# A change to a kernel

A Trainium2 kernel in raw Bass. Each change is traced through the code before it is run; then its result is given, and at the end why.

## The inputs

From the reference program:

~~~python
D_MODEL = 1024
BATCH = 1
SEQ = 256
DEPTH = 1
N_HEADS_ATTN = 8
HEAD_DIM = 64
D_ATTN = N_HEADS_ATTN * HEAD_DIM
Q_BLOCK = 128
D_SSM = D_MODEL // 2
SSM_GROUP = 16
N_SSM_GROUPS = D_SSM // SSM_GROUP
SSM_STATE = 64
DT_MIN = 1e-3
DT_MAX = 1e-1
N_EXPERT_GROUPS = 4
EXPERTS_PER_GROUP = 8
N_EXPERTS = N_EXPERT_GROUPS * EXPERTS_PER_GROUP
TOP_K = 2
D_EXPERT = D_MODEL // 4
D_IN_PROJ = 3 * D_ATTN + N_HEADS_ATTN + D_SSM + 2 * D_MODEL
EPS = 1e-6
NEG_INF = -1e30
DEPTH_2 = 2
N_MIXERS = 2
MEM_LEN = 256
MEM_HEADS = 4
MEM_WIDTH = MEM_HEADS * HEAD_DIM
MIX_WIDTH = D_MODEL - MEM_WIDTH
CONV_WIDTH = 31
MOBA_HEADS = MIX_WIDTH // HEAD_DIM
MOBA_BLOCK = 256
MOBA_TOPK = 3
Q_CHUNK = 64
N_GROUPS = 4
EXPERT_TOPK = 2
D_EXPERT_2 = 512
LN_EPS = 1e-5
DEEPNORM_ALPHA = (2 * DEPTH_2) ** 0.25
DEEPNORM_BETA = (8 * DEPTH_2) ** -0.25
N_CONV_LAYERS = (DEPTH_2 + 1) // 2
N_MOBA_LAYERS = DEPTH_2 // 2
_drawn_inputs = setup_inputs
def setup_inputs(seed=0):
    out = dict(first_inputs(seed))
    for name, value in second_inputs(seed + 1).items():
        if name != "x":
            out[name + "_2"] = value
    return out
def setup_inputs(seed=0):
    import zlib
    import numpy as np
    out = dict(_drawn_inputs(seed))
    spreads = {}
    factors = {'norm_mix_g': 3.116,
     'q_norm_g': 8.0,
     'k_norm_g': 5.363,
     'ssm_A_re': 64.0,
     'ssm_B_re': 3.074,
     'ssm_C_re': 2.871,
     'b_router_group': 12.714,
     'b_router_expert': 14.719,
     'conv_dw_b_2': 5.36,
     'conv_ln_g_2': 74.06,
     'conv_ln_b_2': 71.112,
     'b_rg_2': 7.703,
     'b_re_2': 21.683,
     'norm_ffn_g': 3.304}
    for name, (base, spread) in spreads.items():
        noise = np.random.default_rng([zlib.crc32(name.encode()), seed]).standard_normal(out[name].shape)
        drawn = base * np.exp(spread * noise) if base else spread * noise
        out[name] = __import__('jax').numpy.asarray(drawn.astype(out[name].dtype))
    for name, factor in factors.items():
        out[name] = (out[name] * factor).astype(out[name].dtype)
    return out
~~~

## The kernel

This version passes the check below. Parts that the changes do not touch are left out, as marked.

~~~python
from contextlib import ExitStack
import numpy as np
import concourse.bass as bass
from concourse import mybir
ALU = mybir.AluOpType
ACT = mybir.ActivationFunctionType
AX = mybir.AxisListType
F32 = mybir.dt.float32
I32 = mybir.dt.int32
P = 128
D = 1024
KD = D // P
# ... lines 13 to 18 left out
GROUP = {"e1": 4, "e2": 2, "e3": 2}
# ... lines 20 to 24 left out
NIDS = T + CAPS["e2"]
# ... lines 26 to 34 left out
MIX = 768
# ... lines 36 to 64 left out
FIRST_LOADS = {"e1": (0, 1, 2, 3, 4, 5, 6, 7, 8, 9, 10, 11), "e2": (3, 4, 5, 0, 2, 1), "e3": (1, 2, 3, 4, 0, 5)}
# ... lines 66 to 69 left out
def _build(ctx, nc, ins, out):
# ... lines 71 to 81 left out
    x_sb = sb("x_sb", [P, TH, D])
# ... lines 83 to 89 left out
    before = sb("before", [P, P])
# ... lines 91 to 93 left out
    vec = sb("vec", [P, NVEC])
    rows = sb("rows", [P, 2, D])
    head_sel = rows[:, 0, :].rearrange("p (h t) -> p h t", h=8)
# ... lines 97 to 117 left out
    h_tok = at(0, TH, D)
# ... lines 119 to 134 left out
    P_buf = rows[:, :, :].rearrange("p a (b t) -> p (a b) t", b=4)
# ... lines 136 to 153 left out
    xh = at(0, TH, D)
    S = at(2048, 2, TH, P)
# ... lines 156 to 164 left out
    og = at(6400, D)
# ... lines 166 to 172 left out
    junk = at(12288, D)
    w_memk = xT
    w_memv = at(10880, KD, 256)
    gain = rows[:, 0, :]
    mem_tok = at(9216, TH, D)
# ... lines 178 to 185 left out
    half_ms = small[:, 6:10]
    table_junk = small[:, 13:14]
    ln_r = small[:, 4:6]
    ln_off = small[:, 10:12]
# ... lines 190 to 199 left out
    bn2 = small[:, 152:156].rearrange("p (a b) -> p a b", a=2)
# ... lines 201 to 203 left out
    square_junk = at(14336, D)
    qk_sq = at(13312, TH, 1024)
    tiles = {"e1": (S, Sw, SwT, xg, sg, hT),
             "e2": (at(12288, 1, TH, P), at(12800, 2, TH, P), at(13312, T), at(4096, 2, KD, P), at(13568, 512), at(14080, 4, P))}
    tiles["e3"] = tiles["e2"]
    rest = (og, tiles["e2"][3][:, 1, :, :].rearrange("p k c -> p (k c)"))
# ... lines 210 to 223 left out
    psum = ctx.enter_context(nc.psum_tensor("psum", [P, 8, 512], F32))
# ... lines 225 to 252 left out
        for th in range(TH):
            use2(w, th)
    use2("f")
    for th in range(TH):
        use2("v", th)
    for w in ("qT", "kT"):
        for th in range(TH):
# ... lines 260 to 296 left out
    plan_moe("e2")
    before_moe["e2"] = list(uses)
    plan_turn("x3T", 4)
    use2("qm3")
    for th in range(TH):
# ... lines 302 to 307 left out
    for th in range(TH):
# ... lines 309 to 352 left out
        moe_loads[e], moe_used[e], moe_after[e] = list(loads), list(moe_uses), list(holder)
        holder = [None] * NSLOT
        for s in range(ROWS_SLOT + 1):
            if s == ROWS_SLOT:
                n = 0 if part else 4
            elif part:
                n = 8 if s // 2 in (0, EXTRA_SLOT // 2) else 16
            else:
                n = 4 if s == 6 else 8 * (s < EXTRA_SLOT)
            loads[s] += n
            moe_uses[s] += n
    def load_chunk(sp, c):
        s, _, prior = where[c]
        if isinstance(prior, str):
            full(sp, *last_use[prior])
        else:
            for half in range(2):
                if prior[half]:
                    sp.wait_ge(used[2 * s + half], prior[half] + SEED)
        sp.dma_start(ring[:, s, :], ins["stream"][CHUNKS.index(c)]).then_inc(loaded[2 * s], 16)
    def chunk(pe, c, inner):
        s, before_, _ = where[c]
        pe.wait_ge(loaded[2 * s], 16 * (before_ + 1))
        return ring[:, s, :].rearrange("p (k n) -> p k n", n=inner)
    def moe_slots(e, u):
        if e == "e1":
            return [((6, ROWS_SLOT)[u], 1, 0)] + [(hs, 2, u) for hs in (7, 8, 9, 10, 11, 0, 1, 4, 5, 2, 3)]
        return [((0, EXTRA_SLOT)[u], 1, 0)] + [(2 * w, 2, u) for w in range(1, 6)]
    def moe_view(e, hs):
        if hs == ROWS_SLOT:
            return rows[:, :, :].rearrange("p r d -> p (r d)")
        return ring[:, hs // 2, (hs % 2) * 2048:(hs % 2) * 2048 + (2 if e == "e1" else 4) * 1024]
    def last_half(e, u, w):
        hs, per, at_u = moe_slots(e, u)[w]
        return hs + (e != "e1"), per, at_u
    def half_view(hs):
        return ring[:, hs // 2, (hs % 2) * 2048:(hs % 2 + 1) * 2048]
    def moe_steps(e):
        return [e + n for n in ("_sel", "_gd", "_d21", "_split") + (() if e == "e1" else ("_rest0", "_rest1", "_parts")) + ("_items",) + (("_tap_col",) if e == "e1" else ())]
    def normed(ln, e):
        return [ln + "_var0", e + "_tok0", ln + "_var1", e + "_tok1a", e + "_tok"]
    milestones = {
        "vec": ["x_ms0", "h_tok0", "x_ms1", "h_tok1", "ssm_adt", "ssm_angle", "ssm_powers2", "ssm_state0",
# ... lines 396 to 405 stand in the diff
    def finish(eng, who, name):
        assert milestones[who][said[who]] == name, (name, milestones[who][said[who]])
        said[who] += 1
        eng.sem_inc(finished[who], 1)
    def after(eng, who, name):
        eng.wait_ge(finished[who], milestones[who].index(name) + 1)
    per_step = {"S": 2, "gathA": 1, "gathB": 1, "xgA": 1, "xgB": 1, "silu": 1, "h": 1, "T": 1, "hT": 1, "Sw": 1, "SwT": 1,
                "down": 1, "outA": 1, "outB": 1, "scattered0": 1, "scattered": 1}
    ahead = ("S", "gathA", "gathB", "xgA", "xgB")
    def before_layer(e, name):
        return sum(per_step[name] * (STEPS[x] + (name in ahead)) for x in GROUP if x < e)
    SEED = 1
    def moe_wait(eng, e, name, value):
        eng.wait_ge(flag("moe_" + name), value + (before_layer(e, name) + SEED))
    heads_before = {"at1": 0, "at2": 8, "at3m": 12, "at3": 16}
    def attn_wait(eng, name, what, value):
        per_unit = 1 if what == "logits" else 2
        eng.wait_ge(flag("attn_" + what), per_unit * (value + heads_before[name]))
    def attention_unit(n, causal):
        return n // 2, n % 2, (P if causal and n % 2 == 0 else T)
    OVF_PE = 5
    OVF_VEC = {e: 2 * x + 7 for e, x in GROUP.items()}
    block = ctx.enter_context(nc.Block())
    small_sem = flag("constants_loaded")
    NSMALL = 2
    @block.sync
    def _(sp):
        for th in range(TH):
            sp.dma_start(x_sb[:, th, :], ins["x"][th * P:(th + 1) * P, :]).then_inc(flag(f"x_loaded{th}"), 16)
        sp.dma_start(vec[:, :], ins["vec"]).then_inc(flag("vec_loaded"), 16)
        first = ins["stream"][CHUNKS.index("u")]
        sp.dma_start(ring[:, where["u"][0], 0:SLOT // 2], first[:, 0:SLOT // 2]).then_inc(flag("u_first_rows"), 16)
        sp.dma_start(ring[:, where["u"][0], SLOT // 2:SLOT], first[:, SLOT // 2:SLOT]).then_inc(loaded[2 * where["u"][0]], 16)
        for jj in range(4):
            r = slice(32 * jj, 32 * jj + 32)
            for c_ in range(2):
                own = ins["b_blk"][c_].rearrange("p (q j) s -> p q j s", q=NQ)[r, :, jj, :]
                sp.dma_start(b_rows[r, c_, :, :], own).then_inc(flag("b_loaded"), 16)
        sp.dma_start(wf[:, :, :], ins["wf"]).then_inc(small_sem, 16)
        sp.dma_start(brow[:, :], ins["brow"].partition_broadcast(P)).then_inc(small_sem, 16)
        sp.dma_start(wr[:, :, :], ins["wr"][0]).then_inc(flag("router_w"), 16)
        for c in STREAM[0][1:]:
            load_chunk(sp, c)
        for part, e in enumerate(("e1", "e2", "e3")):
# ... lines 450 to 519 left out
        for th, name in enumerate(("x_final0", "x_final")):
            after(sp, "vec", name)
            sp.dma_start(out[th * P:(th + 1) * P, :], x_sb[:, th, :]).then_inc(flag("stored"), 16)
        sp.wait_ge(flag("stored"), 32)
    @block.gpsimd
    def _(po):
        made = flag("pool_made")
        n = [0]
        def step(ins_):
            n[0] += 1
            ins_.then_inc(made, 1)
            po.wait_ge(made, n[0])
        step(po.memset(ident[:, :], 0.0))
        step(po.affine_select(out=ident[:, :], in_=ident[:, :], compare_op=ALU.not_equal, fill=1.0, base=0,
                              pattern=[[-1, P]], channel_multiplier=1))
        finish(po, "pool", "ident")
        step(po.memset(rows[:, 0, :], 1.0))
# ... lines 537 to 541 left out
        finish(po, "pool", "c_zeros")
# ... lines 543 to 549 left out
        step(po.affine_select(out=before[:, :], in_=before[:, :], compare_op=ALU.is_gt, fill=0.0, base=0,
                              pattern=[[1, P]], channel_multiplier=-1))
# ... lines 552 to 560 left out
        finish(po, "pool", "masks")
        step(po.tensor_scalar(alpha_id[:, :], ident[:, :], ALPHA, None, ALU.mult))
        finish(po, "pool", "alpha_id")
        step(po.memset(no_sum[:, :], 0.0))
        finish(po, "pool", "no_sum")
# ... lines 566 to 570 left out
        for k in range(POOL_LEVELS):
# ... lines 572 to 579 left out
            step(po.tensor_tensor(pw[:, 0, :, Lk:2 * Lk], t1, t2, ALU.subtract))
# ... lines 581 to 583 left out
        finish(po, "pool", "powers_low")
# ... lines 585 to 588 left out
        finish(po, "pool", "tap_id")
# ... lines 590 to 596 left out
        finish(po, "pool", "tap_w")
        po.wait_ge(flag("moe_sum_ready"), 1)
        for a in spans:
            for cols in (slice(0, PAD), slice(SPAN - STACK, SPAN)):
                step(po.memset(a[:, :, cols], 0.0))
        finish(po, "pool", "spans")
    @block.tensor
    def _(pe):
# ... lines 605 to 609 left out
        for e in ("e1", "e2", "e3"):
# ... lines 611 to 625 left out
        def to_T(w, cols, name, rhs, K=KD):
            b = open_bank(pe, *name)
            for n, c in enumerate(cols):
# ... lines 629 to 632 left out
        def to_tok(w, c0, c1, name, th, lhs, k0=0, K=KD, start=True, stop=True, close=True):
# ... lines 634 to 682 left out
        def to_T_steps(w, cols, name, rhs, K=KD, at_once=1):
            b = open_bank(pe, *name)
            for n, c in enumerate(cols):
                for k in range(K):
                    last = mm(psum[:, b, n * T:(n + 1) * T], w[:, k, c * P:(c + 1) * P], rhs[:, k, :],
                              start=(k == 0), stop=(k == K - 1))
                    if (n, k) == (len(cols) - 1, K - 1):
# ... lines 690 to 694 left out
        def residual(name, chunks, lhs, e, tok):
            w = [chunk(pe, c, D) for c in chunks]
            for n in range(4):
                th, hf = n // 2, n % 2
# ... lines 699 to 705 left out
                to_tok(w[0], hf * 512, hf * 512 + 512, (name, n), th, lhs, 0, 4, True, False, False)
                if n == 0:
                    pe.wait_ge(flag("mixed"), 4)
                to_tok(w[1], hf * 512, hf * 512 + 512, (name, n), th, lhs, 4, 4, False, True, True)
# ... lines 710 to 713 left out
        def moe(e, tok):
# ... lines 715 to 734 left out
            for b in range(4):
                pe.wait_ge(bank_free[b], before_moe[e][b])
                mm(psum[:, b, :], (ident if e == "e1" else alpha_id)[:, :], x_sb[:, b // 2, b % 2 * 512:(b % 2 + 1) * 512],
# ... lines 738 to 758 left out
            def gather_parts(par, half):
# ... lines 760 to 762 left out
                for k in range(4):
                    cols = slice((4 * half + k) * P, (4 * half + k + 1) * P)
                    for n in range(3):
                        for th in range(TH):
                            last = mm(psum[:, (4, 7)[half], k * P:(k + 1) * P], parts[n][th][:, cols], S_half[:, par, th, :],
                                      start=(n == 0 and th == 0), stop=(n == 2 and th == TH - 1))
                last.then_inc(flag(("moe_gathA", "moe_gathB")[half]), 1)
            if e == "e2":
# ... lines 771 to 776 left out
            if e == "e2":
# ... lines 778 to 789 left out
            def step_(u, i, keys=False, values=False):
# ... lines 791 to 855 left out
                wv = [views[2 * X + x].rearrange("p (k n) -> p k n", n=D) for x in range(X)]
                for fs, half in ([(range(F), 0), (range(F), 1)] if e == "e1" else
# ... lines 858 to 863 left out
                    for f in fs:
                        for n in blocks:
# ... lines 866 to 870 left out
                            else:
                                w = ring_flat[:, bass.ds(chosen + (4 * SLOT + f * D + half * 512), 512)]
# ... lines 873 to 899 left out
            with pe.If(n > 0):
                with pe.Fori(0, n) as k_:
# ... lines 902 to 925 left out
                    wv = [moe_view(e, moe_slots(e, 0)[2 * X + x][0]).rearrange("p (k n) -> p k n", n=D) for x in range(X)]
# ... lines 927 to 941 left out
            if e == "e2":
                idle_products(4, 5)
        after(pe, "pool", "ident")
        for th in range(TH):
# ... lines 946 to 1016 left out
        for th in range(TH):
# ... lines 1018 to 1031 left out
        def glu_and_ssm():
# ... lines 1033 to 1040 left out
            for n in range(4):
                yield from to_T_steps(chunk(pe, "ps", D), (2 * n, 2 * n + 1), ("ps", n), y_ssm, 4, 2)
# ... lines 1043 to 1051 left out
        w = chunk(pe, "pa", D)
# ... lines 1053 to 1056 left out
        turn_to_T("x2T", x_sb)
# ... lines 1058 to 1098 left out
        w = [chunk(pe, c, D) for c in ("w2o0", "w2o1")]
        for ks in (range(MT, KD), range(MT)):
            for n in range(4):
                th, hf = n // 2, n % 2
                if ks[0] == 0 and n == 3:
                    first_tokens("e2", x_sb)
                b = open_bank(pe, "res2", n) if ks[0] else plan[("res2", n)][0]
                for k in ks:
                    if ks[0] == 0 and n == 0:
                        pe.wait_ge(flag("conv_out"), k + 1)
                    last = mm(psum[:, b, :], yT[:, k, th * P:(th + 1) * P], w[k // 4][:, k % 4, hf * 512:(hf + 1) * 512],
# ... lines 1110 to 1112 left out
        moe("e2", x_sb)
        turn_to_T("x3T", x_sb)
# ... lines 1115 to 1117 left out
        for th in range(TH):
# ... lines 1119 to 1133 left out
        for th in range(TH):
# ... lines 1135 to 1138 left out
        for th in range(TH):
            evacuated(pe, "mv0", th)
            evacuated(pe, "mv1", th)
        w3o = [chunk(pe, c, D) for c in ("w3o0", "w3o1")]
        def project_out(n, k, started):
            th, hf = n // 2, n % 2
            b = plan[("res3", n)][0] if started else open_bank(pe, "res3", n)
            return mm(psum[:, b, :], yT[:, k, th * P:(th + 1) * P], w3o[k // 4][:, k % 4, hf * 512:(hf + 1) * 512],
# ... lines 1147 to 1171 left out
        first_tokens("e3", x_sb)
        moe("e3", x_sb)
    @block.scalar
    def _(ac):
# ... lines 1176 to 1178 left out
        def step(ins_):
            n_chain[0] += 1
            ins_.then_inc(chain, 1)
            ac.wait_ge(chain, n_chain[0])
        def copy_out(name, dst, src):
            read_out(act(dst, src, ACT.Copy), *name)
        def attention(name, heads, out_T, hooks={}):
# ... lines 1186 to 1188 left out
            for n in range(heads + LAG + 1):
                if n in hooks:
                    hooks[n]()
                if n < heads:
                    p, th, W = attention_unit(n, causal)
                    attn_wait(ac, name, "logits", n + 1)
                    for j in range(2):
                        k = buf(n) + j
                        act(P_buf[:, k, 0:W], P_buf[:, k, 0:W], ACT.Exp, bias=nmax[:, k:k + 1],
                            accum_out=psums[:, k:k + 1]).then_inc(flag("attn_exp"), 1)
# ... lines 1199 to 1207 left out
        def moe(e):
# ... lines 1209 to 1216 left out
            finish(ac, "act", e + "_ge")
            after(ac, "vec", e + "_d21")
            step(act(r_p2, r_d21, ACT.Exp))
            finish(ac, "act", e + "_p2")
            if e != "e1":
                for th in range(TH):
                    step(act(parts[0][th], x_sb[:, th, :], ACT.Copy))
                finish(ac, "act", e + "_hi")
            if e != "e3":
                ac.dma_start(wr[:, :, :], ins["wr"][int(e[1])]).then_inc(flag("router_w"), 16)
            if e == "e1":
# ... lines 1228 to 1230 left out
                ac.dma_start(gain_rows[:, :], ins["rows"][3:5, :].rearrange("r (k p) -> (r k) p", p=P)).then_inc(flag("gain_rows"), 16)
            if e == "e2":
                ac.wait_ge(flag("gain_turned"), 1)
                step(act(gain_T[:, :, :].rearrange("p r k -> p (r k)"), psum[:, 5, 0:2 * KD], ACT.Copy))
                finish(ac, "act", "gain_T")
            moe_wait(ac, e, "gathA", 1)
            gathered(0)
            if e != "e1":
                for th in range(TH):
                    after(ac, "vec", e + f"_rest{th}")
                    step(act(parts[1][th], rest[th], ACT.Copy))
                    finish(ac, "act", e + f"_mid{th}")
# ... lines 1243 to 1271 left out
        step(act(table_junk, ident[:, 0:1], ACT.Sqrt))
        for th in range(TH):
            ac.wait_ge(flag(f"x_loaded{th}"), 16)
            step(act(square_junk, x_sb[:, th, :], ACT.Square, accum_out=rms_ms[:, th:th + 1]))
            finish(ac, "act", f"x_sq{th}")
            after(ac, "vec", f"x_ms{th}")
            step(act(rms_r[:, th:th + 1], rms_r[:, th:th + 1], ACT.Sqrt))
            finish(ac, "act", f"x_rms{th}")
# ... lines 1280 to 1285 left out
        finish(ac, "act", "ssm_dt")
        after(ac, "vec", "ssm_adt")
        step(act(s_mag, s_adt, ACT.Exp))
        finish(ac, "act", "ssm_mag")
        after(ac, "vec", "ssm_angle")
        step(act(e_tab[:, 0, :, :].rearrange("p c j -> p (c j)"), s_ang, ACT.Sin))
        finish(ac, "act", "ssm_sin")
# ... lines 1293 to 1295 left out
        for w, c0 in (("q", 0), ("k", 512)):
            for th in range(TH):
                src = full(ac, w, th)
                act(qk_tok[:, th, c0:c0 + 512], src, ACT.Copy)
                read_out(act(qk_sq[:, th, c0:c0 + 512], src, ACT.Square), w, th)
        step(act(q_gain, V("qg"), ACT.Copy, scale=HD ** -0.5))
        after(ac, "vec", "qk_ms")
        step(act(qk_r, qk_r, ACT.Sqrt))
        finish(ac, "act", "qk_rms")
        after(ac, "vec", "f_abs")
        step(act(f_e, f_abs, ACT.Exp, scale=-1.0))
        step(act(f_l, f_e, ACT.Ln, bias=1.0))
        finish(ac, "act", "f_ln")
        for th in range(TH):
            src = full(ac, "v", th)
            copy_out(("v", th), v_tok[:, th, :], src)
        for th in range(TH):
            src = full(ac, "qT", th).rearrange("p (j t) -> p j t", j=4)
            copy = act(qT1[:, :, th * P:(th + 1) * P], src, ACT.Copy, scale=q_gain)
            read_out(copy, "qT", th)
        for th in range(TH):
            src = full(ac, "kT", th).rearrange("p (j t) -> p j t", j=4)
            copy = act(kT1[:, :, th * P:(th + 1) * P], src, ACT.Copy, scale=V("kg"))
# ... lines 1319 to 1334 left out
        ac.dma_start(gain, ins["rows"][0:1, :].partition_broadcast(P)).then_inc(flag("gain_loaded"), 16)
        ac.dma_start(mem_tok, ins["mem"].rearrange("(h p) d -> p h d", p=P)).then_inc(flag("mem_loaded"), 16)
        for th in range(TH):
            for hf in range(2):
                n = 2 * th + hf
                after(ac, "vec", f"x1_{n}")
                step(act(junk[:, 0:512], x_sb[:, th, hf * 512:(hf + 1) * 512], ACT.Square, accum_out=half_ms[:, n:n + 1]))
            finish(ac, "act", f"x1_sq{th}")
            after(ac, "vec", f"x1_ms{th}")
            step(act(rms_r[:, th:th + 1], rms_r[:, th:th + 1], ACT.Sqrt, scale=1.0 / D))
            finish(ac, "act", f"x1_rms{th}")
            take_T("e1xT", (2 * th + 1,))
        moe("e1")
        def load_rows(a):
            for r in range(2):
                ac.dma_start(rows[:, r, :], ins["rows"][a + r:a + r + 1, :].partition_broadcast(P)).then_inc(flag(f"rows{a}"), 16)
        after(ac, "vec", "e1_sum")
        for th in range(TH):
            if th:
                after(ac, "vec", "e1_sum1")
            step(act(x_sb[:, th, 512:D], psum[:, 2 * th + 1, :], ACT.Copy))
            finish(ac, "act", f"x2_{th}")
# ... lines 1357 to 1364 left out
        def conv_gate(n):
            full(ac, "conv", n)
            step(act(gatez[:, n, :], psum[:, plan[("conv", n)][0], T:2 * T], ACT.Sigmoid))
            finish(ac, "act", f"conv_gate{n}")
# ... lines 1369 to 1375 left out
        for n in range(VEC_TILES, MT, 2):
            src = full(ac, "depthwise", n)
            for x in range(2):
                last = act(conv[:, n + x, :], src[:, x * T:(x + 1) * T], ACT.Identity, bias=V("dw_b")[:, n + x:n + x + 1])
            read_out(last, "depthwise", n)
        load_rows(1)
        for n in range(0, MT, 2):
            after(ac, "vec", f"conv_off{n}")
            act(sq[:, n:n + 2, :], conv[:, n:n + 2, :], ACT.Square).then_inc(flag("conv_sq"), 1)
        after(ac, "vec", "conv_var")
        step(act(stat[:, 1, :], stat[:, 1, :], ACT.Sqrt))
        finish(ac, "act", "conv_std")
        for n in range(MT):
            ac.wait_ge(flag("conv_norm"), n + 1)
            act(yT[:, n, :], conv[:, n, :], ACT.Silu, bias=V("ln_b")[:, n:n + 1], scale=V("ln_g")[:, n:n + 1]).then_inc(flag("conv_out"), 1)
        def layer_norm(name, e=None):
            for th in range(TH):
                after(ac, "vec", name + f"_var{th}")
                step(act(ln_r[:, th:th + 1], ln_r[:, th:th + 1], ACT.Sqrt))
                finish(ac, "act", name + f"_std{th}")
                if e:
                    take_T(e + "xT", (2 * th + 1,))
                if name == "ln22":
                    after(ac, "vec", f"ln22_off{th}")
                    step(act(x_sb[:, th, 512:D], psum[:, 2 * th + 1, :], ACT.Identity, bias=ln_off[:, th:th + 1], scale=ln_r[:, th:th + 1]))
                    finish(ac, "act", f"x3_{th}")
        layer_norm("ln21", "e2")
        after(ac, "vec", "e2_tok")
        load_rows(3)
        moe("e2")
        layer_norm("ln22")
        for n in (1, 3):
            src = full(ac, "x3T", n).rearrange("p (k t) -> p k t", k=4)
            for k in range(4):
                last = act(xT[:, 4 + k, (n // 2) * P:(n // 2 + 1) * P], src[:, k, :], ACT.Identity,
                           bias=gain_T[:, 1, 4 + k:5 + k], scale=gain_T[:, 0, 4 + k:5 + k])
            read_out(last, "x3T", n)
        for th in range(TH):
            src = full(ac, "mv1", th)
            copy_out(("mv1", th), v3[:, th, 512:768], src[:, 0:256])
        attention("at3m", 4, yT[:, MT:KD, :])
        for n in range(3):
            src = full(ac, "mk", n)
            copy_out(("mk", n), kT3[:, 2 * n:2 * n + 2, :], src.rearrange("p (a t) -> p a t", a=2))
        for th in range(TH):
            src = full(ac, "mv0", th)
            copy_out(("mv0", th), v3[:, th, 0:512], src)
        attention("at3", 12, yT[:, 0:MT, :])
        load_rows(5)
        layer_norm("ln31", "e3")
# ... lines 1426 to 1432 stand in the diff
        n_chain = [0]
        tt, ts, stt = ve.tensor_tensor, ve.tensor_scalar, ve.scalar_tensor_tensor
        def step(ins_):
            n_chain[0] += 1
            ins_.then_inc(chain, 1)
            ve.wait_ge(chain, n_chain[0])
        def counted(ins_):
            n_chain[0] += 1
            ins_.then_inc(chain, 1)
            return n_chain[0]
        def tell(name):
            finish(ve, "vec", name)
        def over(a, *shape):
            while len(a.shape) < len(shape):
                a = a.unsqueeze(len(a.shape))
            return a.broadcast_to(list(shape))
        def rows_over(a, n):
            return a.unsqueeze(1).broadcast_to([P, n, a.shape[1]])
        def take_T(name, scale=None, which=range(4)):
            for n in which:
                th, kk = n // 2, n % 2
                if kk and name not in ("hT", "memT"):
                    continue
                src = full(ve, name, n).rearrange("p (k t) -> p k t", k=4)
                dst = (memT if name == "memT" else xT)[:, 4 * kk:4 * kk + 4, th * P:(th + 1) * P]
                if scale is None:
                    read_out(ve.tensor_copy(dst, src), name, n)
                else:
                    read_out(tt(dst, src, over(scale[:, 4 * kk:4 * kk + 4], P, 4, P), ALU.mult), name, n)
        def attention(name, heads, op, scalar, causal, hooks={}):
            nbuf, buf = buffers(name)
            for n in range(heads + 1):
                if n in hooks:
                    hooks[n]()
                if n < heads:
                    p, th, W = attention_unit(n, causal)
                    for j in range(2):
                        full(ve, name, "score", n, j)
                    b, k = plan[(name, "score", n, 0)][0], buf(n)
                    if n >= nbuf:
                        full(ve, name, "pt", n - nbuf)
                    dst, src = P_buf[:, k:k + 2, 0:W], psum[:, b:b + 2, 0:W]
                    if name == "at1":
                        for j in range(2):
                            read_out(stt(out=dst[:, j, :], in0=src[:, j, :], scalar=scalar(2 * p + j, th), in1=mask[:, th, 0:W],
                                         op0=op, op1=ALU.add), name, "score", n, j)
                    else:
                        if causal:
                            ins_ = stt(out=dst, in0=src, scalar=scalar(2 * p, th), in1=rows_over(mask[:, th, 0:W], 2), op0=op, op1=ALU.add)
                        else:
                            ins_ = ts(dst, src, scalar(2 * p, th), None, op)
# ... lines 1484 to 1495 left out
                if m >= 0:
                    Wm = attention_unit(m, causal)[2]
                    ve.wait_ge(chain, inverted)
                    for j in range(2):
                        ts(P_buf[:, km + j, 0:Wm], P_buf[:, km + j, 0:Wm], precip[:, km + j:km + j + 1], None, ALU.mult).then_inc(flag("attn_probs"), 1)
        def stats(n, src=None):
            th, hf = n // 2, n % 2
            step(ve.bn_stats(bn6[:, th, hf, :], x_sb[:, th, hf * 512:(hf + 1) * 512] if src is None else src))
        def add_half(name, n, alpha):
            th, hf = n // 2, n % 2
            src = full(ve, name, n)
            dst = x_sb[:, th, hf * 512:(hf + 1) * 512]
            read_out(stt(out=dst, in0=dst, scalar=alpha, in1=src, op0=ALU.mult, op1=ALU.add), name, n)
            evacuated(ve, name, n)
        def variance(name, th):
            step(ve.bn_aggr(bn2[:, th, :], bn6[:, th, :, :]))
            step(ts(ln_r[:, th:th + 1], bn2[:, th, 1:2], 1e-5, None, ALU.add))
            tell(name + f"_var{th}")
        def scaled(name, a, th):
            after(ve, "act", name + f"_std{th}")
            step(ve.reciprocal(ln_r[:, th:th + 1], ln_r[:, th:th + 1]))
        def centred(a, th, cols):
            xh_ = x_sb[:, th, cols]
            step(stt(out=xh_, in0=xh_, scalar=bn2[:, th, 0:1], in1=rows[:, 0, cols], op0=ALU.subtract, op1=ALU.mult))
        def shifted(th, cols):
            xh_ = x_sb[:, th, cols]
            step(stt(out=xh_, in0=xh_, scalar=ln_r[:, th:th + 1], in1=rows[:, 1, cols], op0=ALU.mult, op1=ALU.add))
        whole, halves = slice(0, D), (slice(0, D // 2), slice(D // 2, D))
        def residual_norm(name, ln, a, e):
            ve.wait_ge(flag(f"rows{a}"), 32)
            for th in range(TH):
                for hf in range(2):
                    add_half(name, 2 * th + hf, ALPHA)
                    stats(2 * th + hf)
                    if th and hf == 0:
                        take_T(e + "xT", None, (0,))
                variance(ln, th)
                if th == 0:
                    centred(a, th, whole)
                    scaled(ln, a, th)
                    shifted(th, whole)
                    tell(e + "_tok0")
                else:
                    for cols in halves:
                        centred(a, th, cols)
                    scaled(ln, a, th)
                    for cols, name_ in zip(halves, ("_tok1a", "_tok")):
                        shifted(th, cols)
                        tell(e + name_)
            take_T(e + "xT", None, (2,))
        def residual_rms():
            for th in range(TH):
                for hf in range(2):
                    add_half("res1", 2 * th + hf, 1.0)
                    tell(f"x1_{2 * th + hf}")
                    if th and hf == 0:
                        take_T("e1xT", None, (0,))
                after(ve, "act", f"x1_sq{th}")
                r_ = rms_r[:, th:th + 1]
                step(ts(r_, half_ms[:, 2 * th:2 * th + 1], half_ms[:, 2 * th + 1:2 * th + 2], 1e-6 * D, ALU.add, ALU.add))
                tell(f"x1_ms{th}")
                if th == 0:
                    ve.wait_ge(flag("gain_loaded"), 16)
                after(ve, "act", f"x1_rms{th}")
                step(ve.reciprocal(r_, r_))
                for cols, name_ in zip(halves, ("_tok1a", "_tok") if th else (None, "_tok0")):
                    step(stt(out=xh[:, th, cols], in0=x_sb[:, th, cols], scalar=r_, in1=gain[:, cols], op0=ALU.mult, op1=ALU.mult))
                    if name_:
                        tell("e1" + name_)
            take_T("e1xT", None, (2,))
        def sum_ready(e):
            moe_wait(ve, e, "scattered0", STEPS[e])
# ... lines 1568 to 1574 stand in the diff
                stats(n, psum[:, n, :])
            if which[-1] % 2:
                variance(name, which[-1] // 2)
        def split_pairs():
            cnt, caps = (a.rearrange("p (j x) -> p x j", x=2) for a in (r_cnt, r_caps))
            half = float(2 * BLOCK)
            step(ts(r_big, cnt[:, 0, :], half, None, ALU.is_gt))
            step(stt(out=r_big, in0=cnt[:, 1, :], scalar=float(BLOCK), in1=r_big, op0=ALU.is_le, op1=ALU.mult))
            counted(ts(r_choice, r_big, -float(SLOT), float(SLOT), ALU.mult, ALU.add))
            for x in range(2):
                n = counted(ts(caps[:, x, :], r_big, float(BLOCK) * (1, -1)[x], half, ALU.mult, ALU.add))
            ve.wait_ge(chain, n)
            step(ve.tensor_copy(split[:, 0, :], r_choice))
        def moe(e):
            S, Sw, SwT, xg, sg, hT = tiles[e]
            F = 2 if e == "e1" else 4
            FW = F * P
            X, CAP, OV, EXTRA = GROUP[e], CAPS[e], OVF_VEC[e], PASSES[e]
            last = STEPS[e] // 2 - 1
            n_e = int(e[1]) - 1
            counted(ve.memset(wcomb, 0.0))
            step(ve.memset(rank, -1.0))
            ve.wait_ge(small_sem, 16 * NSMALL)
            src = full(ve, e + "logits")[:, 0:TH * NR].rearrange("p (h n) -> p h n", h=TH)
            read_out(tt(r_L, src, rows_over(brow[:, 8 + n_e * NR:8 + (n_e + 1) * NR], TH), ALU.add), e + "logits")
            evacuated(ve, e + "logits")
            step(ve.tensor_reduce(r_gmax, r_L[:, :, 0:NG], AX.X, ALU.max))
            def first_max(x, top, eq, onehot, within, n):
                flat = lambda a: a.rearrange("p h n -> p (h n)")
                step(tt(eq, x, over(top, P, TH, n), ALU.is_equal))
                step(ve.tensor_tensor_scan(flat(onehot), flat(within[:, :, :]), flat(eq), 0.0, ALU.mult, ALU.add))
                step(stt(out=onehot, in0=onehot, scalar=1.0, in1=eq, op0=ALU.is_equal, op1=ALU.mult))
            first_max(r_L[:, :, 0:NG], r_gmax, r_geq, r_goh, group_in, NG)
            step(ts(r_pen, r_goh, -1.0, 1e30, ALU.add, ALU.mult))
            step(tt(r_EL.rearrange("p h (g x) -> p h g x", g=NG), r_L[:, :, NG:NR].rearrange("p h (g x) -> p h g x", g=NG),
                    over(r_pen, P, TH, NG, EPG), ALU.add))
            step(ve.tensor_reduce(r_m1, r_EL, AX.X, ALU.max))
            first_max(r_EL, r_m1, r_eq, r_oh1, expert_in, NE)
            step(stt(out=r_EL, in0=r_oh1, scalar=-3e38, in1=r_EL, op0=ALU.mult, op1=ALU.add))
            step(ve.tensor_reduce(r_m2, r_EL, AX.X, ALU.max))
            first_max(r_EL, r_m2, r_eq, r_oh2, expert_in, NE)
            step(tt(sel, r_oh1, r_oh2, ALU.add))
            tell(e + "_sel")
            step(tt(r_gd, r_L[:, :, 0:NG], over(r_gmax, P, TH, NG), ALU.subtract))
            tell(e + "_gd")
            step(tt(r_d21, r_m2, r_m1, ALU.subtract))
            tell(e + "_d21")
            step(ts(r_pen2, sel, -1.0, 1000.0, ALU.add, ALU.mult))
# ... lines 1623 to 1629 left out
            tell(e + "_split")
# ... lines 1631 to 1634 left out
            if e != "e1":
                step(tt(r_t, own, rows_over(r_caps, TH), ALU.is_ge))
                step(stt(out=slot[:, :, 0:NE], in0=r_t, scalar=float(T), in1=own, op0=ALU.mult, op1=ALU.add))
# ... lines 1638 to 1666 left out
            step(ts(r_rd, r_p2, 1.0, None, ALU.add))
# ... lines 1668 to 1676 left out
            def thirds():
                step(ts(r_big, r_choice, 1.0 - NSLOT, float(NSLOT * SLOT), ALU.mult, ALU.add))
                step(ve.tensor_copy(split[:, 1, :], r_big))
                after(ve, "act", e + "_hi")
                for th in range(TH):
                    step(tt(rest[th], x_sb[:, th, :], parts[0][th], ALU.subtract))
                    tell(e + f"_rest{th}")
                for th in range(TH):
                    after(ve, "act", e + f"_mid{th}")
                    step(tt(parts[2][th], rest[th], parts[1][th], ALU.subtract))
                tell(e + "_parts")
# ... lines 1688 to 1709 left out
            step(tt(r_cnt, r_cnt, r_caps, ALU.subtract))
# ... lines 1711 to 1715 left out
            step(ts(r_extra, r_extra, float(CAP), None, ALU.mult))
            step(tt(r_extra[:, 0:NE - 1], r_extra[:, 0:NE - 1], r_caps[:, 1:NE], ALU.subtract))
# ... lines 1718 to 1720 left out
            step(stt(out=first_slot, in0=col_id[:, 0:I], scalar=float(CAP), in1=first_slot, op0=ALU.mult, op1=ALU.subtract))
            step(ts(first_slot, first_slot, r_caps[:, 0:1], -float(T), ALU.add, ALU.add))
            step(tt(there, r_pos[:, NE - 1:NE].broadcast_to([P, I]), col_id[:, 0:I], ALU.is_gt))
            step(tt(first_slot, first_slot, there, ALU.mult))
            step(ts(first_slot, first_slot, float(T), None, ALU.add))
# ... lines 1726 to 1732 left out
            tell(e + "_items")
            if e == "e1":
# ... lines 1735 to 1741 left out
                tell("e1_tap_col")
# ... lines 1743 to 1778 left out
        for th in range(TH):
            r_ = rms_r[:, th:th + 1]
            after(ve, "act", f"x_sq{th}")
            step(ts(r_, rms_ms[:, th:th + 1], 1.0 / D, 1e-6, ALU.mult, ALU.add))
            tell(f"x_ms{th}")
            after(ve, "act", f"x_rms{th}")
            step(ve.reciprocal(r_, r_))
            step(ts(h_tok[:, th, :], x_sb[:, th, :], r_, None, ALU.mult))
            tell(f"h_tok{th}")
# ... lines 1788 to 1792 left out
        tell("ssm_adt")
        step(tt(s_th, V("a_im"), s_dt, ALU.mult))
        take_T("hT", V("mix_g"), (2, 3))
        step(ts(sc(6), s_th, 1.0 / (2 * np.pi), ROUND, ALU.mult, ALU.add))
        step(ts(sc(6), sc(6), -ROUND, None, ALU.add))
        step(stt(out=sc(7), in0=sc(6), scalar=-TWO_PI_HI, in1=s_th, op0=ALU.mult, op1=ALU.add))
        step(stt(out=sc(7), in0=sc(6), scalar=-TWO_PI_LO, in1=sc(7), op0=ALU.mult, op1=ALU.add))
        step(ts(sc(5), sc(7), SIN_MAX, -SIN_MAX, ALU.min, ALU.max))
        step(stt(out=sc(6), in0=sc(5), scalar=-1.0, in1=sc(5), op0=ALU.mult, op1=ALU.min))
        step(ts(sc(4), sc(6), np.pi / 2, None, ALU.add))
        tell("ssm_angle")
        after(ve, "act", "ssm_sin")
        for k in range(LEVELS):
            counted(tt(sc(6), e_pow(k, 0), e_pow(k, 0), ALU.mult))
            n = counted(tt(sc(7), e_pow(k, 1), e_pow(k, 1), ALU.mult))
            counted(stt(out=e_pow(k + 1, 1), in0=e_pow(k, 0), scalar=2.0, in1=e_pow(k, 1), op0=ALU.mult, op1=ALU.mult))
            ve.wait_ge(chain, n)
            step(tt(e_pow(k + 1, 0), sc(6), sc(7), ALU.subtract))
        tell("ssm_powers2")
        are, aim = V("a_re"), V("a_im")
        step(tt(sc(6), s_mag, e_pow(0, 0), ALU.mult))
        step(ts(sc(6), sc(6), -1.0, None, ALU.add))
# ... lines 1815 to 1825 left out
        step(tt(sc(10), sc(10), sc(11), ALU.subtract))
# ... lines 1827 to 1831 left out
        for c_ in range(2):
            step(tt(t1, cr, (fr_, fi_)[c_], ALU.mult))
            step(tt(t2, ci, (fi_, fr_)[c_], ALU.mult))
            step(tt(t1, t1, t2, (ALU.subtract, ALU.add)[c_]))
            if c_:
                step(ts(t1, t1, -1.0, None, ALU.mult))
# ... lines 1838 to 1842 left out
        for k in range(POOL_LEVELS, LEVELS):
# ... lines 1844 to 1853 left out
            counted(tt(powers[:, 0, :, Lk:2 * Lk], p1, p2, ALU.subtract))
# ... lines 1855 to 1857 left out
        def ssm_states(q):
# ... lines 1859 to 1864 left out
            for half in range(2):
# ... lines 1866 to 1875 left out
                step(tt(w_[:, 1, :, :], tmp[:, 1, :, :], zs[:, 1, :, :], ALU.subtract))
# ... lines 1877 to 1889 left out
                counted(tt(w_[:, 0, :, :], tmp[:, 0, :, :], w_[:, 0, :, :], ALU.subtract))
                ve.wait_ge(chain, n1)
                step(tt(w_[:, 1, :, :], tmp[:, 1, :, :], w_[:, 1, :, :], ALU.add))
                tell(f"ssm_state{2 * q + half}")
                if half == 0:
# ... lines 1895 to 1898 left out
                    step(tt(carry[:, 0, :], carry[:, 2, :], carry[:, 3, :], ALU.subtract))
# ... lines 1900 to 1902 left out
        def ssm_skip(q):
            src = full(ve, "y", q)
            read_out(stt(out=yg[:, q, :], in0=uT[:, q, :], scalar=V("d_skip")[:, q:q + 1], in1=src[:, 0:T],
# ... lines 1906 to 1910 left out
        for th in range(TH):
            step(ve.tensor_reduce(qk_r[:, th * 16:(th + 1) * 16], qk_sq[:, th, :].rearrange("p (h d) -> p h d", h=16), AX.X, ALU.add))
        step(ts(qk_r, qk_r, 1.0 / HD, 1e-6, ALU.mult, ALU.add))
        tell("qk_ms")
# ... lines 1915 to 1917 left out
        step(stt(out=f_abs, in0=f_raw, scalar=-1.0, in1=f_raw, op0=ALU.mult, op1=ALU.max))
        tell("f_abs")
        after(ve, "act", "qk_rms")
        step(ve.reciprocal(qk_r, qk_r))
        for th in range(TH):
            v3_ = qk_tok[:, th, :].rearrange("p (h d) -> p h d", h=16)
            step(tt(v3_, v3_, over(qk_r[:, th * 16:(th + 1) * 16], P, 16, HD), ALU.mult))
        tell("qk_tok")
        after(ve, "act", "f_ln")
        step(stt(out=f_log, in0=f_raw, scalar=0.0, in1=f_l, op0=ALU.min, op1=ALU.subtract))
        after(ve, "pool", "masks")
        step(ve.tensor_tensor_scan(f_sum, ones_row[0:8, :], f_log, 0.0, ALU.mult, ALU.add))
        for j in range(2):
            step(ts(nF[j * HD:j * HD + 8, :], f_sum, -1.0, None, ALU.mult))
        tell("logf")
# ... lines 1933 to 1940 left out
        def ssm_gated():
# ... lines 1942 to 1944 left out
            tell("y_ssm")
# ... lines 1946 to 1967 left out
        for th in range(TH):
            if th:
                rest_ready("e1")
            step(ve.tensor_copy(x_sb[:, th, 0:512], psum[:, 2 * th, :]))
            tell(f"x2_{th}")
# ... lines 1973 to 1978 left out
        def glu_in(n):
# ... lines 1980 to 1983 left out
            tell(f"glu_in{n}")
# ... lines 1985 to 1993 left out
        for k in range(TAPS):
# ... lines 1995 to 1997 left out
            for n in range(VEC_TILES):
                w = dw[:, n * TAPS + k:n * TAPS + k + 1]
                if k:
                    ve.wait_ge(tap, VEC_TILES * (k - 1) + n + 1)
                    stt(out=conv[:, n, :], in0=hpad[:, n, k:k + T], scalar=w, in1=conv[:, n, :], op0=ALU.mult, op1=ALU.add).then_inc(tap, 1)
                else:
                    ts(conv[:, n, :], hpad[:, n, 0:T], w, V("dw_b")[:, n:n + 1], ALU.mult, ALU.add).then_inc(tap, 1)
        attention("at2", 4, ALU.mult, lambda h, th: HD ** -0.5, False)
        ve.wait_ge(tap, VEC_TILES * TAPS)
        tell("conv_done")
        src = full(ve, "mean")
        read_out(ts(stat[:, 0, :], src[:, 0:T], 1.0 / MIX, None, ALU.mult), "mean")
        evacuated(ve, "mean")
        for n in range(0, MT, 2):
            step(tt(conv[:, n:n + 2, :], conv[:, n:n + 2, :], rows_over(stat[:, 0, :], 2), ALU.subtract))
            tell(f"conv_off{n}")
        src = full(ve, "var")
        read_out(ts(stat[:, 1, :], src[:, 0:T], 1.0 / MIX, 1e-5, ALU.mult, ALU.add), "var")
        evacuated(ve, "var")
        tell("conv_var")
        after(ve, "act", "conv_std")
        step(ve.reciprocal(stat[:, 1, :], stat[:, 1, :]))
        for n in range(MT):
            tt(conv[:, n, :], conv[:, n, :], stat[:, 1, :], ALU.mult).then_inc(flag("conv_norm"), 1)
        residual_norm("res2", "ln21", 1, "e2")
        moe("e2")
        sum_ready("e2")
        sum_stats("ln22", 0, 1)
        rest_ready("e2")
        sum_stats("ln22", 2)
        for th in range(TH):
            if th:
                sum_stats("ln22", 3)
            scaled("ln22", 3, th)
            step(ts(ln_off[:, th:th + 1], bn2[:, th, 0:1], ln_r[:, th:th + 1], -1.0, ALU.mult, ALU.mult))
            tell(f"ln22_off{th}")
            step(ts(x_sb[:, th, 0:512], psum[:, 2 * th, :], ln_r[:, th:th + 1], ln_off[:, th:th + 1], ALU.mult, ALU.add))
            tell(f"x3_{th}")
        after(ve, "act", "gain_T")
        for n in (0, 2):
            src = full(ve, "x3T", n).rearrange("p (k t) -> p k t", k=4)
            for k in range(4):
                last = ts(xT[:, k, (n // 2) * P:(n // 2 + 1) * P], src[:, k, :], gain_T[:, 0, k:k + 1], gain_T[:, 1, k:k + 1], ALU.mult, ALU.add)
            read_out(last, "x3T", n)
        src = full(ve, "qm3").rearrange("p (a t) -> p a t", a=2)
        read_out(ve.tensor_copy(qT3m, src), "qm3")
        def take_queries(n):
            src = full(ve, "mq", n).rearrange("p (a t) -> p a t", a=2)
            read_out(ve.tensor_copy(qT3[:, 2 * n:2 * n + 2, :], src), "mq", n)
        for n in (1, 3):
            full(ve, "x3T", n)
        ve.wait_ge(flag("rows3"), 32)
        for r, op in enumerate((ALU.mult, ALU.add)):
            for th in range(TH):
                last = counted(tt(x_sb[:, th, :], x_sb[:, th, :], rows[:, r, :], op))
            ve.wait_ge(chain, last)
        take_queries(0)
        attention("at3m", 4, ALU.mult, lambda h, th: HD ** -0.5, False)
        take_queries(1)
        take_queries(2)
        attention("at3", 12, ALU.mult, lambda h, th: HD ** -0.5, True)
        residual_norm("res3", "ln31", 5, "e3")
        moe("e3")
        sum_ready("e3")
# ... lines 2062 to 2072 stand in the diff
def _tiles(w, c0, c1, slot=True):
    w = w[:, c0:c1]
    k = w.shape[0] // P
    w = w.reshape(k, P, c1 - c0).transpose(1, 0, 2)
    if k * (c1 - c0) < SLOT:
        out = np.zeros((P, SLOT), np.float32)
        if k == KD:
            out.reshape(P, KD, 512)[:, :, :c1 - c0] = w
        else:
            out[:, :k * (c1 - c0)] = w.reshape(P, -1)
        return out
    return w.reshape(P, -1)
def _experts(w):
    e, r, c = w.shape
    return np.ascontiguousarray(w.reshape(e, r // P, P, c).transpose(0, 2, 1, 3).reshape(e, P, (r // P) * c))
def _layout(a):
    w_in = a["w_in"][0]
    chunks = {"u": _tiles(w_in, 1544, 2056), "q": _tiles(w_in, 0, 512), "k": _tiles(w_in, 512, 1024),
              "v": _tiles(w_in, 1024, 1536), "glu": _tiles(a["w_glu"][0], 0, 512),
              "pa": _tiles(a["w_proj_attn"][0], 0, D), "ps": _tiles(a["w_proj_ssm"][0], 0, D),
              "memkv": _tiles(a["w_mem_kv_2"], 0, 512)}
    for n in range(4):
        chunks[f"g{n}"] = _tiles(w_in, 2056 + 512 * n, 2568 + 512 * n)
    for name, w in (("wo", a["w_out"][0]), ("w2o", a["w_o_2"][0]), ("w3o", a["w_o_2"][1])):
        for n in range(2):
            chunks[f"{name}{n}"] = _tiles(w[512 * n:512 * (n + 1)], 0, D)
    cw = a["conv_w_in_2"][0]
    for n in range(3):
        cols = [cw[:, c + P * (2 * n + m):c + P * (2 * n + m + 1)] for m in range(2) for c in (0, MIX)]
        chunks[f"c{n}"] = _tiles(np.concatenate(cols, 1), 0, 512)
    chunks["c3"] = _tiles(cw, 2 * MIX, 2 * MIX + 256)
    mw = a["moba_w_in_2"][0]
    for n in range(5):
        chunks[f"m{n}"] = _tiles(mw, 512 * n, 512 * (n + 1))
    out = {"stream": np.stack([chunks[c] for c in CHUNKS])}
    by_part = lambda v: v.reshape(-1, P).T
    state = lambda v: v.reshape(NJ, 2 * HD).T
    cmat = lambda c: c.transpose(0, 2, 1).reshape(NJ, P, 16).transpose(1, 0, 2).reshape(P, NJ * 16)
    ldt = np.repeat(a["ssm_log_dt"][0][:, None], HD, axis=1)
    parts = {"mix_g": by_part(a["norm_mix_g"][0]), "qg": np.tile(a["q_norm_g"][0], 2)[:, None],
             "kg": np.tile(a["k_norm_g"][0], 2)[:, None], "a_re": state(a["ssm_A_re"][0]), "a_im": state(a["ssm_A_im"][0]),
             "log_dt": state(ldt), "d_skip": by_part(a["ssm_D"][0]), "dw_b": by_part(a["conv_dw_b_2"][0]),
# ... lines 2115 to 2132 left out
    rows = [a["norm_ffn_g"][0]]
    for n in range(2):
        rows += [a["ln1_g_2"][n], a["ln1_b_2"][n], a["ln2_g_2"][n], a["ln2_b_2"][n]]
    out["rows"] = np.stack(rows)
    out["x"] = a["x"][0]
    out["mem"] = a["mem_2"][0]
    for e, (g, u, d) in (("e1", (a["w_expert_gate"][0], a["w_expert_up"][0], a["w_expert_down"][0])),
                         ("e2", tuple(a[n][0].reshape(NE, *a[n].shape[3:]) for n in ("w_gate_2", "w_up_2", "w_down_2"))),
# ... lines 2141 to 2143 left out
def kernel(**inputs):
# ... lines 2145 to 2149 left out
    out = nc.dram_tensor("out_x", (T, D), F32, kind="ExternalOutput").ap()
    build(nc, named, out)
    r = _run(nc, [{f"in_{n}": v for n, v in arrays.items()}], core_ids=[0])
    return r.results[0]["out_x"].reshape(1, T, D)
~~~

## The check

Each version is built for the chip and then run in the instruction-level simulator with its race detector on. The run must end, and the outputs must be finite and agree with the reference within bounds. A version can fail by a data race, a semaphore race, a deadlock, NaN or inf, wrong values, a read of memory that it has not written, or a refusal by the build. The simulator fills memory that was never written with NaN and refuses most reads of bytes that still belong to an earlier tile.

## Change 1, to the kernel above

~~~diff
--- before.py
+++ after.py
@@ -396,10 +396,10 @@
                 "ssm_state1", "qk_ms", "f_abs", "qk_tok", "logf"] + [f"ssm_state{n}" for n in range(2, 2 * NQ)] + ["y_ssm", "x1_0", "x1_1", "x1_ms0", "e1_tok0", "x1_2", "x1_3", "x1_ms1", "e1_tok1a", "e1_tok"] + moe_steps("e1")
         + ["e1_sum", "x2_0", "e1_sum1", "x2_1"] + [f"glu_in{n}" for n in range(MT)] + ["conv_done", "conv_off0", "conv_off2", "conv_off4", "conv_var"]
         + normed("ln21", "e2") + moe_steps("e2") + ["e2_sum", "ln22_var0", "ln22_off0", "x3_0", "ln22_var1", "ln22_off1", "x3_1"] + normed("ln31", "e3") + moe_steps("e3")
-        + ["e3_sum", "ln32_var0", "x_final0", "ln32_var1", "x_final"],
+        + ["e3_sum", "ln32_var0", "e3_sum1", "x_final0", "ln32_var1", "x_final"],
         "act": ["x_sq0", "x_rms0", "x_sq1", "x_rms1", "ssm_dt", "ssm_mag", "ssm_sin", "qk_rms", "f_ln", "x1_sq0", "x1_rms0", "x1_sq1", "x1_rms1", "e1_ge", "e1_p2", "x2_0", "x2_1"]
         + [f"conv_gate{n}" for n in range(MT)] + ["conv_std", "ln21_std0", "ln21_std1", "e2_ge", "e2_p2", "e2_hi", "gain_T", "e2_mid0", "e2_mid1", "ln22_std0", "x3_0", "ln22_std1", "x3_1",
-                                                  "ln31_std0", "ln31_std1", "e3_ge", "e3_p2", "e3_hi", "e3_mid0", "e3_mid1", "ln32_std0", "ln32_std1"],
+                                                  "ln31_std0", "ln31_std1", "e3_ge", "e3_p2", "e3_hi", "e3_mid0", "e3_mid1", "ln32_std0", "ln32_mean1", "ln32_sq1", "ln32_std1"],
         "pool": ["ident", "c_zeros", "masks", "alpha_id", "no_sum", "powers_low", "tap_id", "tap_w", "spans"]}
     finished = {who: flag(who + "_finished") for who in milestones}
     said = {who: 0 for who in milestones}
@@ -1426,7 +1426,21 @@
         after(ac, "vec", "e3_tok")
         load_rows(7)
         moe("e3")
-        layer_norm("ln32")
+        after(ac, "vec", "ln32_var0")
+        step(act(ln_r[:, 0:1], ln_r[:, 0:1], ACT.Sqrt))
+        finish(ac, "act", "ln32_std0")
+        after(ac, "vec", "e3_sum1")
+        for hf in range(2):
+            step(act(junk[:, 0:512], psum[:, 2 + hf, :], ACT.Identity, accum_out=half_ms[:, hf:hf + 1]))
+        step(act(half_ms[:, 0:1], half_ms[:, 0:1], ACT.Identity, scale=-1.0 / D))
+        step(act(ln_off[:, 1:2], half_ms[:, 1:2], ACT.Identity, scale=-1.0 / D, bias=half_ms[:, 0:1]))
+        finish(ac, "act", "ln32_mean1")
+        for hf in range(2):
+            step(act(junk[:, 0:512], psum[:, 2 + hf, :], ACT.Square, bias=ln_off[:, 1:2], accum_out=half_ms[:, 2 + hf:3 + hf]))
+        finish(ac, "act", "ln32_sq1")
+        after(ac, "vec", "ln32_var1")
+        step(act(ln_r[:, 1:2], ln_r[:, 1:2], ACT.Sqrt, scale=1.0 / D))
+        finish(ac, "act", "ln32_std1")
     @block.vector
     def _(ve):
         chain = flag("vec_chain")
@@ -1568,7 +1582,7 @@
             tell(e + "_sum")
         def rest_ready(e):
             moe_wait(ve, e, "scattered", STEPS[e])
-            if e == "e1":
+            if e != "e2":
                 tell(e + "_sum1")
         def sum_stats(name, *which):
             for n in which:
@@ -2062,11 +2076,17 @@
         ve.wait_ge(flag("rows7"), 32)
         for th in range(TH):
             if th:
+                after(ve, "act", "ln32_mean1")
+            else:
+                sum_stats("ln32", 0, 1)
                 rest_ready("e3")
-            sum_stats("ln32", 2 * th, 2 * th + 1)
             for hf, cols in enumerate(halves):
-                step(stt(out=x_sb[:, th, cols], in0=psum[:, 2 * th + hf, :], scalar=bn2[:, th, 0:1], in1=rows[:, 0, cols],
-                         op0=ALU.subtract, op1=ALU.mult))
+                step(stt(out=x_sb[:, th, cols], in0=psum[:, 2 * th + hf, :], scalar=ln_off[:, 1:2] if th else bn2[:, 0, 0:1], in1=rows[:, 0, cols],
+                         op0=ALU.add if th else ALU.subtract, op1=ALU.mult))
+                if th and hf == 0:
+                    after(ve, "act", "ln32_sq1")
+                    step(ts(ln_r[:, 1:2], half_ms[:, 2:3], half_ms[:, 3:4], 1e-5 * D, ALU.add, ALU.add))
+                    tell("ln32_var1")
             scaled("ln32", 7, th)
             shifted(th, whole)
             tell(("x_final0", "x_final")[th])
~~~

### Trace

1. The hunks, in order.
 - Milestones: `"e3_sum1"` enters the vec list between `"ln32_var0"` and `"x_final0"`. `"ln32_mean1"` and `"ln32_sq1"` enter the act list between `"ln32_std0"` and `"ln32_std1"`.
 - Scalar: `layer_norm("ln32")` is replaced by explicit code. It touches `ln_r`, `ln_off[:, 1:2]`, `half_ms` columns 0 to 3, `junk[:, 0:512]` and PSUM banks 2 and 3.
 - `rest_ready`: it now also tells `e3_sum1` for e3.
 - Vector tail: `sum_stats` covers only banks 0 and 1. For th=1 the statistics come from Scalar, and banks 2 and 3 are read by `stt`.

2. Do the milestone orders match the code?
 - Vector says `e3_sum` in `sum_ready`. `sum_stats("ln32", 0, 1)` ends with `which[-1] % 2` = 1, so `variance(name, 0)` tells `ln32_var0`. `rest_ready("e3")` tells `e3_sum1`, and `tell` gives `x_final0`. At th=1, hf=0 comes `ln32_var1`, then `x_final`. This is the new list.
 - Scalar says std0, mean1, sq1, std1, also as listed.
 - For e1 `e != "e2"` still holds and for e2 it does not, so the earlier layers keep their tells. The assert in `finish` is met.

3. Is there a wait cycle?
 - Scalar waits for var0, then e3_sum1. Vector reaches both before its first wait on Scalar, which is std0 in `scaled("ln32", 7, 0)`.
 - Vector then waits for mean1, which needs only e3_sum1, and for sq1, which needs only Scalar's own chain.
 - Scalar waits for var1, told before Vector waits for std1. No cycle is found.

4. Is the arithmetic right?
 - The two Identity passes put the sums of banks 2 and 3 in `half_ms[:, 0:1]` and `[:, 1:2]`.
 - The next step makes column 0 equal to -s0/1024. `ln_off[:, 1:2]` = -s1/1024 + column 0 = -mean.
 - `ACT.Square` with this bias sums (x-mean)² into columns 2 and 3; `2 + hf:3 + hf` gives 2:3 and 3:4.
 - Vector adds them with `1e-5 * D`, and Sqrt with `scale=1.0 / D` yields sqrt(var + 1e-5). `scaled` takes the reciprocal.
 - The `stt` with `ALU.add` of -mean equals the old subtraction. `shifted` is unchanged. The values agree with a layer norm.

5. Are the new operands legal?
 - Scalar reads PSUM and writes fp32 SBUF. A bias as a `[P, 1]` operand and an accumulator output are forms that the Trainium skill's ScalarE page gives.
 - `ts` takes one `[P, 1]` scalar and one immediate, as in `x1_ms`.
 - Each `stt` has one PSUM tensor input and one SBUF tensor, within the one-PSUM-input rule. Nothing is refused here.

6. Does `junk` hit live data? `junk = at(12288, D)`, so its first 512 columns are 12288 to 12799. The e3 tile set puts S at `at(12288, 1, TH, P)`, 256 columns, and the next tile starts at 12800.
 - Scalar writes junk only after `e3_sum1`, which Vector tells after `moe_wait(ve, e, "scattered", STEPS[e])`. TensorE completes matmuls in program order, so gathers that read S before the last scatter are finished.
 - Vector's own writes of S precede its tell. The lines of the overflow path are partly left out; nothing printed puts an S access after this point.

7. Do the small columns race?
 - `ln_r[:, 0:1]` is rooted on Scalar after var0 and inverted on Vector after std0. `ln_r[:, 1:2]` is written on Vector, rooted after var1 and inverted after std1.
 - `ln_off[:, 1:2]` was last read by Vector in ln22, long before e3_sum1. Its new reader waits for mean1.
 - Columns 2 and 3 of `half_ms` are read after sq1. Each same-engine link passes through `step`, which waits on its chain. These close.

8. PE against readers: banks 0 and 1 are read after `scattered0`, banks 2 and 3 after `scattered`. Scalar inherits the latter through `e3_sum1`. While Scalar's Identity passes read banks 2 and 3, Vector's th=0 `stt` reads banks 0 and 1. This is disjoint.

9. What are both engines doing after mean1? Scalar goes straight on to `act(junk[:, 0:512], psum[:, 2 + hf, :], ACT.Square, ...)` with hf=0, which reads bank 2 on all 128 partitions. Vector, released by `after(ve, "act", "ln32_mean1")`, issues `stt(... in0=psum[:, 2 * th + hf, :] ...)` with th=1, hf=0. That is also bank 2, all partitions.
 - Does anything order the two? The next wait, `after(ve, "act", "ln32_sq1")`, stands behind the `stt` of hf=0. Scalar waits on Vector again only at var1, after both Squares. So nothing orders the bank 2 Square and the bank 2 `stt`.
 - hf=1 is different: the bank 3 `stt` follows the sq1 wait, so it is ordered after both Squares.

10. Is a pair of reads harmless? No bytes are written, so it is no ordinary data race. The Trainium skill's PSUM page, however, states that two engines on one bank and quadrant at once raise `PSUM_COLLISION`, a ScalarE read with a VectorE read included, and that colliding readers mostly get wrong data.

11. Would the two meet in time? By the VectorE page's rough cycle counts, Vector after e3_sum1 spends about 660 ns on each th=0 `stt`, then a reciprocal, then about 1130 ns on `shifted`. It reaches bank 2 near 2.5 µs.
 - Scalar spends about 570 ns on each Identity pass and some 400 ns on the two small steps, then about 570 ns on the first Square. It leaves bank 2 near 2.1 µs, later with accumulator and semaphore costs.
 - The windows are close. The separation is by chance, not by a semaphore, so a detector that works by ordering meets the pair on every schedule and one that works by overlap may miss it.

12. Does the rest of the kernel keep these two engines apart by bank? In the x2 copies Vector takes `2 * th` and Scalar `2 * th + 1`. ln22 splits the same way, and x3T gives Vector n = 0, 2 and Scalar n = 1, 3. The new bank 2 pair departs from that split among the printed lines.

13. Weighing. Milestones, arithmetic, operands and SBUF reuse close. The one fault left is the unordered bank 2 access by Scalar's Square and Vector's `stt`, a PSUM bank conflict by the PSUM page. The doubt is whether two reads are reported when their windows may miss one another. If they are not, the version passes. The forecast is a bank conflict, with a pass the close alternative.

Verdict before the run: it fails with a data race (chance of passing: 42 in 100).

### Result

The version failed with a data race.

~~~text
PsumBankConflict: PSUM bank conflict (core 0): DVE READ(psum) and the earlier Activation READ(psum) both use PSUM bank 2, partitions 0-31, and nothing orders them: the earlier instruction is Activation instruction #432 and engine DVE is only synchronized with Activation instructions through #431.
Prior Instruction I-7094 : ACT Activation out=[dt.float32@space_set+36864:[[39936, 128], [1, 512]], dt.float32@small_set+8:[[256, 128], [1, 1]]] in=[dt.float32@psum_set+1024:[[4096, 128], [1, 512]], dt.float32@small_set+11:[[256, 128], [1, 1]], 1, 0] func=ActivationFunctionType.Square  update:S[act_chain]++1
Current Instruction I-9878 : DVE TensorScalarPtr wait:S[act_finished]>=45 out=[dt.float32@x_sb_set+1024:[[2048, 128], [1, 512]]] in=[dt.float32@psum_set+1024:[[4096, 128], [1, 512]], dt.float32@small_set+11:[[256, 128], [1, 1]], dt.float32@rows_set:[[2048, 128], [1, 512]]] op0=AluOpType.add reverse0=False op1=AluOpType.mult reverse1=False apply_transpose=False is_tensor_scalar_addr=False is_scalar_tensor_tensor=True is_tensor_tensor_scan=False negate_second_output=False  update:S[vec_chain]++1
~~~

## Trying a fix

Step 9 found this: Activation #432 is the bank 2 Square, and DVE's `stt` waits `S[act_finished]>=45`, `ln32_mean1`, which covers only #431. The repair tried here signals after that Square; releasing Vector there still lets its bank 2 `stt` overlap the bank 3 Square.

~~~diff
--- before.py
+++ after.py
@@ -1435,8 +1435,7 @@
         step(act(half_ms[:, 0:1], half_ms[:, 0:1], ACT.Identity, scale=-1.0 / D))
         step(act(ln_off[:, 1:2], half_ms[:, 1:2], ACT.Identity, scale=-1.0 / D, bias=half_ms[:, 0:1]))
-        finish(ac, "act", "ln32_mean1")
         for hf in range(2):
             step(act(junk[:, 0:512], psum[:, 2 + hf, :], ACT.Square, bias=ln_off[:, 1:2], accum_out=half_ms[:, 2 + hf:3 + hf]))
-        finish(ac, "act", "ln32_sq1")
+            finish(ac, "act", ("ln32_mean1", "ln32_sq1")[hf])
         after(ac, "vec", "ln32_var1")
         step(act(ln_r[:, 1:2], ln_r[:, 1:2], ACT.Sqrt, scale=1.0 / D))
~~~

`step` waits for the bank 2 Square before `ln32_mean1` is told, so Vector's bank 2 `stt` follows it. The bank 3 `stt` still waits for `ln32_sq1`. The milestone order and counts stay the same, and Scalar needs nothing new from Vector, so no wait cycle appears. A fault that the first one hid, in the final variance or the store, remains possible but seems unlikely; a pass is expected. Chance of passing: 92 in 100.

The patched version passed the check.

The run confirms that ordering Vector's bank 2 `stt` behind the bank 2 Square clears the report, and the check found nothing hidden behind it; the patched version was not run on a chip. The patch cures the fault. It gives up the overlap of that Square with the `stt`, and `ln32_mean1` now also tells that bank 2 is free. Waiting for `ln32_sq1` before the th=1 loop would also do, without the bank 3 overlap.

## Why change 1 failed

The deciding rule is the Trainium skill's PSUM page: two engines on one bank and quadrant at once collide, reads against reads included. Before the change Vector alone read banks 2 and 3 in this tail, for the statistics and for the `stt`, so its own queue kept those reads apart.

By that page, where the two reads overlap on a chip, the run can end with status 1004 and the readers mostly get wrong data, near the edge of the overlap even without the error. Whether they overlap in this kernel's timing was not run.

The trace in hindsight. Step 9 decided it. Steps 11 and 13 left open whether two unordered reads are reported. They are, and the report is worded by order ("nothing orders them"), so step 11's rough timing did not matter to the checker; its estimate that Scalar leaves bank 2 "near 2.1 µs" was not run. Step 12's split by bank holds for the copies only: in ln22 Vector's `sum_stats` also reads banks 1 and 3, and the `ln22_off` tells put those reads before Scalar's. Step 6 rested partly on left-out overflow lines; the patched version keeps that use of `junk` and passed.

To carry over. When a change moves part of a PSUM evacuation to another engine, list each engine's reads of every bank after the tell that releases the other; two reads by Scalar and Vector that share a bank and a quadrant need an order as a write would.
